# Layer-0 modulation: shift moved from the vector engine to matmuls, with wider weight loads and a reordered start phase

A Trainium2 kernel in raw Bass, reviewed for correctness before it was run.

## The reference

~~~python
import jax, jax.numpy as jnp
from jax import lax
import numpy as np
D_MODEL = 1024
BATCH = 1
SEQ = 2048
DEPTH = 2
EPS = 1e-6
GLA_HEADS = 4
GLA_DK = 64
GLA_DV = 128
GLA_GATE_RANK = 16
GLA_TAU = 16.0
GLA_CHUNK = 64
GLA_WIDTH = GLA_HEADS * GLA_DV
MLA_HEADS = 4
MLA_Q_RANK = 256
MLA_KV_RANK = 128
MLA_NOPE = 128
MLA_ROPE = 64
MLA_V = 128
MLA_QBLOCK = 128
MLA_WIDTH = MLA_HEADS * MLA_V
ROPE_THETA = 10000.0
SG_GROUPS = 8
SG_WIDTH = 2 * D_MODEL
SG_CHUNK = 128
N_EVEN = (DEPTH + 1) // 2
N_ODD = DEPTH // 2
EVEN_SPLITS = (GLA_HEADS * GLA_DK, GLA_HEADS * GLA_DK, GLA_WIDTH, GLA_GATE_RANK, GLA_GATE_RANK, GLA_WIDTH,
               MLA_Q_RANK, MLA_KV_RANK, MLA_ROPE, MLA_WIDTH)
EVEN_IN = sum(EVEN_SPLITS)
ODD_IN = 3 * SG_WIDTH
kernel_name = "hybrid_gla_mla_gmlp_encoder"
def _split(x, sizes):
    out, o = [], 0
    for s in sizes:
        out.append(x[..., o:o + s])
        o += s
    return out
def rms_norm(x, g):
    xf = x.astype(jnp.float32)
    y = xf * lax.rsqrt(jnp.mean(xf * xf, axis=-1, keepdims=True) + EPS)
    return (y * g.astype(jnp.float32)).astype(x.dtype)
def layer_norm(x, g, b):
    xf = x.astype(jnp.float32)
    mu = jnp.mean(xf, axis=-1, keepdims=True)
    var = jnp.mean(jnp.square(xf - mu), axis=-1, keepdims=True)
    y = (xf - mu) * lax.rsqrt(var + EPS)
    return (y * g.astype(jnp.float32) + b.astype(jnp.float32)).astype(x.dtype)
def apply_rope(x, cos, sin):
    x1, x2 = jnp.split(x, 2, axis=-1)
    return jnp.concatenate([x1 * cos - x2 * sin, x2 * cos + x1 * sin], axis=-1)
def gla_scan(q, k, v, g, strict):
    B, S, H, dk = q.shape
    dv = v.shape[-1]
    N = S // GLA_CHUNK
    def to_chunks(t):
        return t.reshape(B, N, GLA_CHUNK, H, t.shape[-1]).transpose(1, 0, 3, 2, 4)
    mask = jnp.tril(jnp.ones((GLA_CHUNK, GLA_CHUNK), bool), k=-1 if strict else 0)
    def step(state, inp):
        qc, kc, vc, gc = inp
        b = jnp.cumsum(gc, axis=2)
        diff = b[:, :, :, None, :] - b[:, :, None, :, :]
        decay = jnp.exp(jnp.where(mask[None, None, :, :, None], diff, -jnp.inf))
        att = jnp.einsum('bhid,bhjd,bhijd->bhij', qc, kc, decay)
        o = jnp.einsum('bhij,bhjv->bhiv', att, vc) + jnp.einsum('bhid,bhdv->bhiv', qc * jnp.exp(b), state)
        b_last = b[:, :, -1, :]
        state = jnp.exp(b_last)[..., None] * state + jnp.einsum(
            'bhjd,bhjv->bhdv', kc * jnp.exp(b_last[:, :, None, :] - b), vc)
        return state, o
    s0 = jnp.zeros((B, H, dk, dv), jnp.float32)
    _, outs = lax.scan(step, s0, (to_chunks(q), to_chunks(k), to_chunks(v), to_chunks(g)))
    return outs.transpose(1, 0, 3, 2, 4).reshape(B, S, H, dv)
def gla_branch(q, k, v, a_f, a_b, z, w2_f, b_f, w2_b, b_b, g_norm):
    B, S, _ = q.shape
    q = q.reshape(B, S, GLA_HEADS, GLA_DK) * (GLA_DK ** -0.5)
    k = k.reshape(B, S, GLA_HEADS, GLA_DK)
    v = v.reshape(B, S, GLA_HEADS, GLA_DV)
    g_f = (jax.nn.log_sigmoid((a_f @ w2_f + b_f).astype(jnp.float32)) / GLA_TAU).reshape(B, S, GLA_HEADS, GLA_DK)
    g_b = (jax.nn.log_sigmoid((a_b @ w2_b + b_b).astype(jnp.float32)) / GLA_TAU).reshape(B, S, GLA_HEADS, GLA_DK)
    o_f = gla_scan(q, k, v, g_f, False)
    flip = lambda t: jnp.flip(t, axis=1)
    o_b = flip(gla_scan(flip(q), flip(k), flip(v), flip(g_b), True))
    o = rms_norm((o_f + o_b).astype(z.dtype), g_norm).reshape(B, S, GLA_WIDTH)
    return o * jax.nn.silu(z)
def mla_branch(cq, ckv, kr, z, g_q, w_uq, g_kv, w_ukv, cos, sin):
    B, S, _ = cq.shape
    q = (rms_norm(cq, g_q) @ w_uq).reshape(B, S, MLA_HEADS, MLA_NOPE + MLA_ROPE)
    qn, qr = q[..., :MLA_NOPE], q[..., MLA_NOPE:]
    qr = apply_rope(qr, cos[:, :, None, :], sin[:, :, None, :])
    kv = (rms_norm(ckv, g_kv) @ w_ukv).reshape(B, S, MLA_HEADS, MLA_NOPE + MLA_V)
    kn, v = kv[..., :MLA_NOPE], kv[..., MLA_NOPE:]
    kr = apply_rope(kr, cos, sin)
    scale = (MLA_NOPE + MLA_ROPE) ** -0.5
    nb = S // MLA_QBLOCK
    qn_b = (qn * scale).reshape(B, nb, MLA_QBLOCK, MLA_HEADS, MLA_NOPE).transpose(1, 0, 2, 3, 4)
    qr_b = (qr * scale).reshape(B, nb, MLA_QBLOCK, MLA_HEADS, MLA_ROPE).transpose(1, 0, 2, 3, 4)
    def attend(blk):
        qn_i, qr_i = blk
        s = jnp.einsum('bqhd,bkhd->bhqk', qn_i, kn) + jnp.einsum('bqhr,bkr->bhqk', qr_i, kr)
        p = jax.nn.softmax(s.astype(jnp.float32), axis=-1).astype(v.dtype)
        return jnp.einsum('bhqk,bkhd->bqhd', p, v)
    o = lax.map(attend, (qn_b, qr_b))
    o = o.transpose(1, 0, 2, 3, 4).reshape(B, S, MLA_WIDTH)
    return o * jax.nn.silu(z)
def sgmlp_branch(p, g_ln, b_ln, w_s, b_s):
    B, S, _ = p.shape
    uv, z = p[..., :2 * SG_WIDTH], p[..., 2 * SG_WIDTH:]
    uv = jax.nn.gelu(uv, approximate=False)
    u, v = uv[..., :SG_WIDTH], uv[..., SG_WIDTH:]
    v = layer_norm(v, g_ln, b_ln)
    n = S // SG_CHUNK
    vc = v.reshape(B, n, SG_CHUNK, SG_GROUPS, SG_WIDTH // SG_GROUPS)
    mixed = jnp.einsum('gij,bnjgc->bnigc', w_s, vc) + b_s.T[:, :, None]
    return u * mixed.reshape(B, S, SG_WIDTH) * jax.nn.silu(z)
def setup_inputs(seed: int = 0) -> dict:
    key = jax.random.key(seed)
    ks = jax.random.split(key, 32)
    nrm = lambda k, shape, s: jax.random.normal(k, shape, jnp.float32) * s
    gain = lambda k, shape: 1.0 + nrm(k, shape, 0.02)
    D = D_MODEL
    x = nrm(ks[0], (BATCH, SEQ, D), 1.0)
    c = nrm(ks[1], (BATCH, D), 1.0)
    positions = jnp.arange(SEQ, dtype=jnp.int32)[None, :] + jax.random.randint(ks[2], (BATCH, 1), 0, 1024, jnp.int32)
    return {
        "x": x,
        "c": c,
        "positions": positions,
        "w_mod": nrm(ks[3], (DEPTH, D, 3 * D), 0.5 * D ** -0.5),
        "b_mod": nrm(ks[4], (DEPTH, 3 * D), 0.1),
        "g_pre": gain(ks[5], (DEPTH, D)),
        "g_post": gain(ks[6], (DEPTH, D)),
        "w_in_e": nrm(ks[7], (N_EVEN, D, EVEN_IN), D ** -0.5),
        "gla_w_gate_f": nrm(ks[8], (N_EVEN, GLA_GATE_RANK, GLA_HEADS * GLA_DK), GLA_GATE_RANK ** -0.5),
        "gla_b_gate_f": nrm(ks[9], (N_EVEN, GLA_HEADS * GLA_DK), 0.5),
        "gla_w_gate_b": nrm(ks[10], (N_EVEN, GLA_GATE_RANK, GLA_HEADS * GLA_DK), GLA_GATE_RANK ** -0.5),
        "gla_b_gate_b": nrm(ks[11], (N_EVEN, GLA_HEADS * GLA_DK), 0.5),
        "gla_g_norm": gain(ks[12], (N_EVEN, GLA_DV)),
        "mla_g_q": gain(ks[13], (N_EVEN, MLA_Q_RANK)),
        "mla_w_uq": nrm(ks[14], (N_EVEN, MLA_Q_RANK, MLA_HEADS * (MLA_NOPE + MLA_ROPE)), MLA_Q_RANK ** -0.5),
        "mla_g_kv": gain(ks[15], (N_EVEN, MLA_KV_RANK)),
        "mla_w_ukv": nrm(ks[16], (N_EVEN, MLA_KV_RANK, MLA_HEADS * (MLA_NOPE + MLA_V)), MLA_KV_RANK ** -0.5),
        "w_out_e": nrm(ks[17], (N_EVEN, GLA_WIDTH + MLA_WIDTH, D), (GLA_WIDTH + MLA_WIDTH) ** -0.5),
        "w_in_o": nrm(ks[18], (N_ODD, D, ODD_IN), D ** -0.5),
        "sg_g_norm": gain(ks[19], (N_ODD, SG_WIDTH)),
        "sg_b_norm": nrm(ks[20], (N_ODD, SG_WIDTH), 0.02),
        "sg_w_s": nrm(ks[21], (N_ODD, SG_GROUPS, SG_CHUNK, SG_CHUNK), SG_CHUNK ** -0.5),
        "sg_b_s": 1.0 + nrm(ks[22], (N_ODD, SG_GROUPS, SG_CHUNK), 0.1),
        "w_out_o": nrm(ks[23], (N_ODD, SG_WIDTH, D), SG_WIDTH ** -0.5),
    }
def reference(x, c, positions, w_mod, b_mod, g_pre, g_post, w_in_e, gla_w_gate_f, gla_b_gate_f,
              gla_w_gate_b, gla_b_gate_b, gla_g_norm, mla_g_q, mla_w_uq, mla_g_kv, mla_w_ukv, w_out_e,
              w_in_o, sg_g_norm, sg_b_norm, sg_w_s, sg_b_s, w_out_o):
    inv_freq = 1.0 / (ROPE_THETA ** (jnp.arange(0, MLA_ROPE, 2, dtype=jnp.float32) / MLA_ROPE))
    ang = positions.astype(jnp.float32)[..., None] * inv_freq
    cos, sin = jnp.cos(ang).astype(x.dtype), jnp.sin(ang).astype(x.dtype)
    c_act = jax.nn.silu(c)
    for l in range(DEPTH):
        mod = c_act @ w_mod[l] + b_mod[l]
        shift, scale, gate = jnp.split(mod[:, None, :], 3, axis=-1)
        h = rms_norm(x, g_pre[l]) * (1.0 + scale) + shift
        if l % 2 == 0:
            e = l // 2
            (gq, gk, gv, ga_f, ga_b, gz, cq, ckv, kr, mz) = _split(h @ w_in_e[e], EVEN_SPLITS)
            o_a = gla_branch(gq, gk, gv, ga_f, ga_b, gz, gla_w_gate_f[e], gla_b_gate_f[e],
                             gla_w_gate_b[e], gla_b_gate_b[e], gla_g_norm[e])
            o_b = mla_branch(cq, ckv, kr, mz, mla_g_q[e], mla_w_uq[e], mla_g_kv[e], mla_w_ukv[e], cos, sin)
            y = jnp.concatenate([o_a, o_b], axis=-1) @ w_out_e[e]
        else:
            o = l // 2
            y = sgmlp_branch(h @ w_in_o[o], sg_g_norm[o], sg_b_norm[o], sg_w_s[o], sg_b_s[o]) @ w_out_o[o]
        x = x + gate * rms_norm(y, g_post[l])
    return x
_drawn_inputs = setup_inputs
def setup_inputs(seed=0):
    import zlib
    import numpy as np
    out = dict(_drawn_inputs(seed))
    spreads = {}
    factors = {'g_pre': 3.381,
     'g_post': 6.079,
     'gla_g_norm': 8.0,
     'mla_g_q': 8.0,
     'mla_g_kv': 8.0,
     'sg_g_norm': 8.0,
     'sg_b_norm': 8.0,
     'sg_b_s': 2.708}
    for name, (base, spread) in spreads.items():
        noise = np.random.default_rng([zlib.crc32(name.encode()), seed]).standard_normal(out[name].shape)
        drawn = base * np.exp(spread * noise) if base else spread * noise
        out[name] = __import__('jax').numpy.asarray(drawn.astype(out[name].dtype))
    for name, factor in factors.items():
        out[name] = (out[name] * factor).astype(out[name].dtype)
    return out
~~~

## The kernel before

This version passed the check below.

Parts that the change does not touch are left out, as marked.

~~~python
from contextlib import ExitStack
import numpy as np
import concourse.bass as bass
from concourse import mybir
F32 = mybir.dt.float32
F32R = mybir.dt.float32r
I32 = mybir.dt.int32
ALU = mybir.AluOpType
ACT = mybir.ActivationFunctionType
AX = mybir.AxisListType.X
ds = bass.ds
P = 128
D = 1024
S = 2048
KD = D // P
NT = S // P
NB = S // 512
EPS = 1e-6
TAU = 16.0
GH, DK, DV, RANK = 4, 64, 128, 16
MH, NOPE, ROPE, MV = 4, 128, 64, 128
QR, KVR = 256, 128
SGW = 2048
CT = SGW // P
SG_G = 8
LEVELS = [64, 32, 16, 8, 4, 2, 1]
NLV = len(LEVELS)
SM_SCALE = float(NOPE + ROPE) ** -0.5
O_GQ, O_GK, O_GV = 0, 256, 512
O_GA, O_GZ = 1024, 1056
O_CQ, O_CKV, O_KR, O_MZ = 1568, 1824, 1952, 2016
T_GA, T_GK, T_GQ, T_GV, T_CQ, T_CKV, T_GZ, T_MZ = 0, 1, 2, 5, 9, 11, 12, 16
O_RKR = 2 * RANK
N_TILES = 20
NPAIR = N_TILES // 2
C_ID, C_MASK = 0, P
HB = P // 2
C_INVF = C_MASK + NLV * HB
C_N = C_INVF + 3
def emit(nc, a, out):
    def scratch(name, shape):
        return nc.dram_tensor(name, shape, F32, kind="Internal").ap()
# ... lines 43 to 51 left out
    with ExitStack() as ctx:
        def sem(name):
            return ctx.enter_context(nc.semaphore(name))
        def at(name, off, shape, dt=F32):
            return nc.alloc_sbuf_tensor_at(name, shape, dt, offset=off)
        K = 1024
# ... lines 58 to 60 left out
        mod_a = at("mod_a", base + 1024, [P, 2, KD])
        mod_b = at("mod_b", base + 1088, [P, 2, KD])
        cvec = at("cvec", base + 1152, [P, KD])
        gpre = at("gpre", base + 1184, [P, 2, KD])
        small = at("small", base + 1248, [P, 80])
# ... lines 66 to 72 left out
        X0 = H0 + 128 * K
        macc0 = at("macc0", H0 + 36 * K, [P, 2, 2 * D])
        mw0 = at("mw0", H0 + 4 * K, [P, 4, 2 * D])
        whi0 = at("whi0", X0, [P, 2, KD, P], F32R)
        wlo0 = at("wlo0", X0 + 8 * K, [P, 2, KD, P], F32R)
# ... lines 78 to 83 left out
        nt1 = at("nt1", X0 + 58 * K, [P, 4, 512])
        junk1 = at("junk1", X0 + 66 * K, [P, D])
        wraw1 = at("wraw1", X0 + 58 * K, [P, 2, D])
        whi1 = at("whi1", X0, [P, 2, KD, P], F32R)
        wlo1 = at("wlo1", X0 + 8 * K, [P, 2, KD, P], F32R)
        W0, W1 = (wraw0, whi0, wlo0), (wraw1, whi1, wlo1)
        PS = ctx.enter_context(nc.psum_tensor("PS", [P, 8, 512], F32))
        s_const = sem("s_const")
        s_set = sem("s_set")
        s_csl = sem("s_csl")
        def const_load(sp):
            sp.dma_start(cvec[:, :], a["cvec"]).then_inc(s_const, 16)
            sp.dma_start(ident[:, :], a["cst"][:, C_ID:C_ID + P]).then_inc(s_const, 16)
            sp.dma_start(gpre[:, :, :], a["gpre"]).then_inc(s_const, 16)
        def const_pool(pool):
            pool.memset(ones[:, :], 1.0).then_inc(s_set, 1)
            pool.memset(negh[:, :], -0.5).then_inc(s_set, 1)
            pool.memset(zero[:, :], 0.0).then_inc(s_set, 1)
            pool.memset(eps, EPS).then_inc(s_set, 1)
        def const_act(act):
            act.wait_ge(s_const, 48)
            act.activation(cvec[:, :], cvec[:, :], ACT.Silu).then_inc(s_csl, 1)
        s_gp = sem("s_gp")
        s_mw = [sem("s_mw%d" % j) for j in range(4)]
        s_mz = sem("s_mz")
        s_macc = sem("s_macc")
        s_mps = sem("s_mps")
        s_mod = sem("s_mod")
        def mod_rows(sp):
            sp.wait_ge(s_mz, 1)
            sp.dma_start(macc0[0:1, :, 0:D], a["bmod"][0:1, 0:2 * D].rearrange("o (h d) -> o h d", h=2)).then_inc(s_gp, 16)
        def gate_rows(sp):
            for l in range(2):
                sp.dma_start(gate[:, l, :], a["gpost"][l:l + 1, :].broadcast_to([P, D])).then_inc(s_gp, 16)
        def mod_load(sp, n):
            half, k = n // KD, n % KD
            if n >= 4:
                sp.wait_ge(s_macc, n - 3)
            sp.dma_start(mw0[:, n % 4, 0:D], a["wmod"][0, k * P:(k + 1) * P, half * D:(half + 1) * D]).then_inc(s_mw[n % 4], 16)
        def mod_start(dve):
            dve.memset(macc0[:, :, 0:D], 0.0).then_inc(s_mz, 1)
        def mod_sum(dve, n):
            half, k = n // KD, n % KD
            dve.wait_ge(s_mw[n % 4], 16 * (n // 4 + 1))
            if n:
                dve.wait_ge(s_macc, n)
            acc = macc0[:, half, 0:D]
            dve.scalar_tensor_tensor(acc, mw0[:, n % 4, 0:D], cvec[:, k:k + 1], acc, ALU.mult, ALU.add).then_inc(s_macc, 1)
        def mod_cols(pe, acc, half):
            for k in range(KD):
                j = half * KD + k
                mm = pe.matmul(PS[:, 0, j:j + 1], acc[:, k * P:(k + 1) * P], ones[:, 0:1], start=True, stop=True)
            return mm
        def mod_pe(pe):
            pe.wait_ge(s_set, 1)
            for half in range(2):
                pe.wait_ge(s_macc, KD * (half + 1))
                mm = mod_cols(pe, macc0[:, half, 0:D], half)
            mm.then_inc(s_mps, 1)
        def mod_end(dve, l):
            dve.wait_ge(s_mps, l + 1)
            dve.scalar_tensor_tensor(mod_a[:, l, :], PS[:, 0, KD:2 * KD], 1.0, gpre[:, l, :], ALU.add, ALU.mult
                                     ).then_inc(s_mod, 1)
            dve.tensor_copy(mod_b[:, l, :], PS[:, 0, 0:KD]).then_inc(s_mod, 1)
        s_x = [sem("s_x0"), sem("s_x1")]
        s_sq = sem("s_sq")
        s_rs = sem("s_rs")
        s_xn = sem("s_xn")
        s_tp = sem("s_tp")
        s_hh = sem("s_hh")
        s_hl = sem("s_hl")
        def x_tile(g, t):
            return xt[:, g % 2, t, :] if g < 4 else (xt4 if g == 4 else xt5)[:, t, :]
        def norm_load(sp, l, groups):
            src = a["x"] if l == 0 else x1
            for g in groups:
                q = g % 4
                if l == 0 and g >= 2:
                    sp.wait_ge(s_tp, 8 * (g - 1))
                if g >= 6:
                    sp.wait_ge(s_tp, 8 * g)
                if l:
                    for u in range(2):
                        sp.wait_ge(s_ost[u], 32 * (q + 1))
                dst = xt[:, g % 2, :, :] if l == 0 else (xt4 if g == 4 else xt5)[:, :, :]
                sp.dma_start(dst, src[q * 512:(q + 1) * 512, :].rearrange("(t p) d -> p t d", p=P)
                             ).then_inc(s_x[g % 2], 16)
        s_h32 = [sem("s_h32a"), sem("s_h32d")]
# ... lines 172 to 188 left out
        def norm_act(act, m):
            l, (k, b) = m // 32, h_block(m)
            if m % 32 == 0:
                act.wait_ge(s_mod, 2 * l + 2)
            if k % 2 == 0:
                act.wait_ge(s_tp, m + 1)
                if m >= 4:
                    act.wait_ge(s_hl, m - 3)
                act.activation(nt(l)[:, m % 4, :], PS[:, h_bank(m), :], ACT.Identity, bias=mod_b[:, l, k:k + 1],
                               scale=mod_a[:, l, k:k + 1]).then_inc(s_h32[0], 1)
                act.activation(hTh[:, k, b], PS[:, h_bank(m), :], ACT.Identity, bias=mod_b[:, l, k:k + 1],
                               scale=mod_a[:, l, k:k + 1]).then_inc(s_hh, 1)
            else:
# ... lines 202 to 217 left out
        def norm_dve(dve, g):
            l = g // 4
            for m in range(8 * g, 8 * g + 8, 2):
                k = (m + 1) % 8
                dve.wait_ge(s_tp, m + 2)
                if m % 32 == 0:
                    dve.wait_ge(s_mod, 2 * l + 2)
                if m >= 4:
                    dve.wait_ge(s_hl, m - 2)
                dve.tensor_scalar(nt(l)[:, (m + 1) % 4, :], PS[:, h_bank(m + 1), :], mod_a[:, l, k:k + 1], mod_b[:, l, k:k + 1],
                                  ALU.mult, ALU.add).then_inc(s_h32[1], 1)
                for n in (m, m + 1):
# ... lines 230 to 232 left out
                    dve.tensor_tensor(hTl[:, k, b], nt(l)[:, n % 4, :], hTh[:, k, b].bitcast(F32), ALU.subtract
                                      ).then_inc(s_hl, 1)
        def norm_pe(pe, m):
            g, k = m // 8, m % 8
            if k == 0:
# ... lines 238 to 273 left out
        NBLK = 4 * N_TILES
        BLOCKS = [(j % 2, j // 2) for j in range(8)] + [(j // 4, j % 4) for j in range(8, NBLK)]
        def proj_load(sp, g):
            tile_load(sp, "wT", g, g // 2, g % 2, W0)
        def proj_split(pool, g):
# ... lines 279 to 281 left out
        def proj_store(sp, j):
            g, tb = BLOCKS[j]
            sp.wait_ge(s_pev, j + 1)
            sp.dma_start(projT[g, :, tb * 512:(tb + 1) * 512], pev[:, j % 2, :]).then_inc(s_pst[j % 2], 16)
        def proj_evict(act, j):
            g, tb = BLOCKS[j]
            act.wait_ge(s_pb, 9 + j)
            if j >= 2:
                act.wait_ge(s_pst[j % 2], 16 * (j // 2))
            act.activation(pev[:, j % 2, :], PS[:, j % 2, :], ACT.Silu if g >= T_GZ else ACT.Copy).then_inc(s_pev, 1)
        def proj_block(pe, j):
            g, tb = BLOCKS[j]
            if tb == 0:
                pe.wait_ge(s_wlo, g + 3)
            if j >= 2:
                pe.wait_ge(s_pev, j - 1)
            tile_block(pe, g % 2, tb, j % 2, W0, 8 * tb if j < 8 else None)
        def first_split_act(act, g):
            act.wait_ge(s_wr[g], 16)
            act.activation(whi0[:, g, :, :].rearrange("p k c -> p (k c)"), wraw0[:, g, :], ACT.Copy).then_inc(s_whi, 1)
        def first_split_dve(dve, g):
            dve.wait_ge(s_whi, g + 1)
            dve.tensor_tensor(wlo0[:, g, :, :].rearrange("p k c -> p (k c)"), wraw0[:, g, :],
                              whi0[:, g, :, :].rearrange("p k c -> p (k c)").bitcast(F32), ALU.subtract).then_inc(s_wlo, 1)
        MOD_CUT = 12
        def start_sp(sp):
            const_load(sp)
            mod_rows(sp)
            norm_load(sp, 0, (0,))
            for n in range(MOD_CUT):
                mod_load(sp, n)
            for g in range(2):
                proj_load(sp, g)
            for n in range(MOD_CUT, 2 * KD):
                mod_load(sp, n)
            norm_load(sp, 0, (1,))
            sp.wait_ge(s_macc, 2 * KD)
            gate_rows(sp)
            norm_load(sp, 0, (2,))
            for g in range(2, 4):
                proj_load(sp, g)
            norm_load(sp, 0, (3,))
            for j in range(8):
                proj_store(sp, j)
        def start_act(act):
            norm_act_front(act, 0)
            for g in range(2):
                first_split_act(act, g)
            for m in range(8):
                norm_act(act, m)
            norm_act_front(act, 1)
            for g in range(1, 4):
                proj_evict(act, 2 * g - 2)
                proj_evict(act, 2 * g - 1)
                for k in range(8):
                    norm_act(act, 8 * g + k)
                if g < 3:
                    norm_act_front(act, g + 1)
            proj_evict(act, 6)
            proj_evict(act, 7)
        def start_dve(dve):
            mod_start(dve)
            dve.wait_ge(s_csl, 1)
            dve.wait_ge(s_gp, 16)
            for n in range(2 * KD):
                mod_sum(dve, n)
                if n == 4:
                    norm_dve_scale(dve, 0)
                if n == MOD_CUT:
                    first_split_dve(dve, 0)
                if n == MOD_CUT + 1:
                    first_split_dve(dve, 1)
            mod_end(dve, 0)
            norm_dve(dve, 0)
            for g in range(1, 4):
                norm_dve_scale(dve, g)
                norm_dve(dve, g)
        def start_pool(pool):
            pool.wait_ge(s_const, 48)
            for g in range(4):
                norm_pool_front(pool, g)
        def start_pe(pe):
            pe.wait_ge(s_const, 48)
            for m in range(6):
                norm_pe(pe, m)
            mod_pe(pe)
            for m in range(6, 8):
                norm_pe(pe, m)
            for j in range(8):
                proj_block(pe, j)
                if j % 2 and j < 7:
                    for k in range(8):
                        norm_pe(pe, 4 * j + 4 + k)
        gb2 = at("gb2", X0 + 69 * K, [P, 4])
        ggn = at("ggn", X0 + 69 * K + 32, [P, 1])
        gtot = at("gtot", X0 + 69 * K + 64, [P, 4, NT])
        gtots = at("gtots", X0 + 69 * K + 320, [P, 4, NT])
        ga = at("ga", X0 + 24 * K, [2 * RANK, S])
        gt1 = at("gt1", X0 + 32 * K, [P, 2, 512])
        greset = at("greset", X0 + 36 * K, [P, 512])
        gw2 = at("gw2", X0 + 38 * K, [2 * RANK, 4 * P])
        gt2 = at("gt2", X0 + 60 * K, [P, 2, 512])
        gcum = at("gcum", X0 + 64 * K, [P, 2, 512])
        s_gc = sem("s_gc")
        s_gm = sem("s_gm")
        s_gl = sem("s_gl")
        s_ga = sem("s_ga")
        s_gmin = sem("s_gmin")
        s_gcum = sem("s_gcum")
        s_gtot = sem("s_gtot")
        s_gst = sem("s_gst")
        NG = 8
        UNITS = [(n, 2 * half + u) for n in (2, 3, 0, 1) for half in range(2) for u in range(2)]
# ... lines 395 to 407 left out
        def gates_pe(pe, i):
# ... lines 409 to 413 left out
            for u in range(2):
                n, tb = UNITS[2 * i + u]
                pe.matmul(PS[:, 2 + 2 * (i % 2) + u, :], gw2[:, n * P:(n + 1) * P], ga[:, tb * 512:(tb + 1) * 512],
                          start=True, stop=True).then_inc(s_gl, 1)
        def gates_act(act, i):
            n = UNITS[2 * i][0]
# ... lines 420 to 488 left out
        NU = 2 * NT
# ... lines 490 to 541 left out
        def level_pe(pe, y):
# ... lines 543 to 548 left out
            for l in range(NLV + 1):
                o = (l - 1) % (NLV + 1) * HB
                for b in range(2):
                    mine = slice(HB * b, HB * b + HB)
                    its = slice(HB * (1 - b), HB * (2 - b)) if l == 0 else mine
                    for h in range(2):
                        r = slice(DK * h, DK * h + DK)
                        kk = xa[r, p, 0, l, mine] if l < NLV else l_kq[r, t % 2 * 2 + p, 0, mine]
                        qq = xa[r, p, 1, l, its] if l < NLV else l_kq[r, t % 2 * 2 + p, 1, its]
                        mm = pe.matmul(PS[mine, 2 + 2 * p + h, o:o + HB], kk, qq, start=True, stop=True)
            mm.then_inc(s_mlv, 1)
        def level_sums(dve, y):
# ... lines 561 to 668 left out
        def back_contribution(pe, n):
# ... lines 670 to 673 left out
            for h in range(GH):
                r = slice(DK * (h % 2), DK * (h % 2) + DK)
                mm = pe.matmul(PS[r, 6, (2 + h // 2) * DV:(3 + h // 2) * DV], kfT[:, h * DK:(h + 1) * DK],
                               vv[:, h * DV:(h + 1) * DV], start=True, stop=True)
            mm.then_inc(s_bc, 1)
        Y_BACK = NU - NT
        def proj_sp(sp):
            gates_load(sp)
            for i in range(NG):
                j = 8 + i
                if j % 4 == 0:
                    proj_load(sp, j // 4 + 2)
                proj_store(sp, j)
                if i:
                    gates_store(sp, i - 1)
            proj_load(sp, 6)
            proj_store(sp, 8 + NG)
            gates_store(sp, NG - 1)
# ... lines 692 to 695 left out
            for y in range(NU):
                j, n = 17 + 2 * y, y - Y_BACK
                if y and y % 2 == 0 and j // 4 + 2 < N_TILES:
                    proj_load(sp, j // 4 + 2)
                if 0 <= n < NT - 1:
                    back_store_s(sp, n)
# ... lines 702 to 914 left out
        Q_COL = {1: 0, 3: 1, 4: 4, 5: 6, 6: 2, 7: 5, 8: 7, 9: 3}
        Q_ORD = {n: o for o, n in enumerate(Q_COL)}
        NOPE_USE, ROT_USE, SWAP_USE = (1, 3, 6, 9), (4, 7), (5, 8)
        LAT_USES = {1: ((0,), (1,)), 2: ((2, 3), (4,)), 3: ((5,), (6, 7)), 4: ((8,), (9,))}
        N_ANG = 11
        POS_AT = {3: 2, 7: 3}
# ... lines 921 to 1132 left out
        def lat_pe(pe, t, part):
# ... lines 1134 to 1136 left out
            for n in LAT_USES[ph][part]:
# ... lines 1138 to 1148 left out
                if n == 0:
                    pe.wait_ge(s_psq, 2 * tb + 2)
                    for u in range(4):
                        tok = slice(u * P, (u + 1) * P)
                        for k in range(2):
                            pe.matmul(bank[:, u:u + 1], sqq[:, k, tok], ones[:, 0:1], start=(k == 0), stop=(k == 1))
                        mm = pe.matmul(bank[:, 4 + u:5 + u], sqk[:, tok], ones[:, 0:1], start=True, stop=True)
                    mm.then_inc(s_pss, 1)
                elif n == 2:
                    pe.wait_ge(s_pk, tb + 1)
                    for u in range(4):
                        mm = pe.matmul(bank[:, u * P:(u + 1) * P], rq2[:, 1, 4 * tb + u:4 * tb + u + 1].broadcast_to([P, P]),
                                       ident[:, :], start=True, stop=True)
                    mm.then_inc(s_prb, 1)
                else:
# ... lines 1164 to 1357 left out
        def main_pe(pe):
# ... lines 1359 to 1368 left out
            def contribution(t):
# ... lines 1370 to 1374 left out
                for h in range(GH):
                    r = slice(DK * (h % 2), DK * (h % 2) + DK)
                    mm = pe.matmul(PS[r, 7, h // 2 * DV:(h // 2 + 1) * DV], m_kT[t % 2][:, h * DK:(h + 1) * DK],
                                   vals[:, h * DV:(h + 1) * DV], start=True, stop=True)
                mm.then_inc(s_mc, 1)
            def outputs(t):
# ... lines 1381 to 1391 left out
                for h in range(GH):
                    o = PS[:, o_bank(t), h * P:(h + 1) * P]
                    back = m_vs[s][:, (GH + h // 2) * DV:(GH + 1 + h // 2) * DV] if t else st[:, (NT - 1) % 2, h // 2, :]
                    pe.matmul(o, vals[:, h * DV:(h + 1) * DV], attT[s][:, h, :], start=True, stop=False)
                    pe.matmul(o, m_st[:, t % 2, h // 2, :], qf[t % 2][:, 0, h, :], start=False, stop=False)
                    mm = pe.matmul(o, back, qf[t % 2][:, 1, h, :], start=False, stop=True)
                mm.then_inc(s_mo, 1)
            def sums(t):
# ... lines 1400 to 1405 left out
                for h in range(GH):
                    mm = pe.matmul(PS[:, n_bank(t), h:h + 1], osq[:, h * P:(h + 1) * P], ones[:, 0:1], start=True, stop=True)
                mm.then_inc(s_mss, 1)
            def spread(t):
                pe.wait_ge(s_mrr, 2 * t + 2)
                for h in range(GH):
                    mm = pe.matmul(PS[:, n_bank(t), h * P:(h + 1) * P], ocol[:, t % 2, h:h + 1].broadcast_to([P, P]), ident[:, :],
                                   start=True, stop=True)
                mm.then_inc(s_mrb, 1)
            turn(0)
# ... lines 1416 to 1458 left out
        def piece_pe(pe, n):
            if n >= 2:
                pe.wait_ge(s_kl, n - 1)
            bank, tok = PS[:, 6 + n % 2, :], slice(n * P, (n + 1) * P)
            pe.matmul(bank, ckh[:, tok], wvh[:, :], start=True, stop=False)
            pe.matmul(bank, ckl[:, tok], wvh[:, :], start=False, stop=False)
            pe.matmul(bank, ckh[:, tok], wvl[:, :], start=False, stop=True).then_inc(s_kp, 1)
        def piece_act(act, n):
            act.wait_ge(s_kp, n + 1)
# ... lines 1468 to 1488 left out
        s_oa, E_oa = s_bk, NT
        s_mlg = sem("s_mlg")
        s_rb = sem("s_rb")
        s_rz = sem("s_rz")
        s_ast = sem("s_ast")
        NP_ = NT // 2
        def heads(eng, step):
            for h in range(MH):
                step(h, 0)
                with eng.Fori(1, NP_) as i:
                    step(h, i)
        def mod1_start(pool):
            for u in range(2):
                pool.wait_ge(s_qn[u], 32 * NB)
                pool.wait_ge(s_qr[u], 64 * NB)
            pool.wait_ge(s_sin, E_sin + 3 * NB)
            pool.memset(macc1[:, :], 0.0).then_inc(s_mz, 1)
            pool.memset(maccg[:, :], 0.0).then_inc(s_mz, 1)
        def mod1_rows(sp):
            sp.wait_ge(s_mz, 3)
            sp.dma_start(macc1[0:1, :], a["bmod"][1:2, :]).then_inc(s_gp, 16)
            sp.dma_start(maccg[0:1, :], a["bmod"][0:1, 2 * D:]).then_inc(s_gp, 16)
        def mod1_load(sp, h, i, u):
            l, c = (0, 2 * D + u * 512) if h == MH - 1 else (1, (2 * h + u) * 512)
            sp.wait_ge(s_macc, i * 2 + (h * NT + u + 2 * KD - 1))
            sp.dma_start(mw1[:, u, :], a["wmod"][l:l + 1, ds(i * P, P), c:c + 512].rearrange("a p f -> (a p) f")).then_inc(s_mw[u], 16)
        def mod1_sum(dve, h, i, u):
            acc = maccg[:, u * 512:(u + 1) * 512] if h == MH - 1 else macc1[:, (2 * h + u) * 512:(2 * h + u + 1) * 512]
            dve.wait_ge(s_mw[u], i * 16 + 16 * (h * NP_ + KD // 2 + 1))
            dve.wait_ge(s_macc, i * 2 + (h * NT + u + 2 * KD - 1))
            if h == 0 and isinstance(i, int) and i == 0 and u == 0:
                dve.wait_ge(s_gp, 80)
            dve.scalar_tensor_tensor(acc, mw1[:, u, :], cvec[:, ds(i, 1)], acc, ALU.mult, ALU.add).then_inc(s_macc, 1)
        def mod1_pe(pe):
            pe.wait_ge(s_macc, 2 * KD + MH * NT)
            for half in range(2):
                mod_cols(pe, macc1[:, half * D:(half + 1) * D], half)
            for bank, src in ((1, macc1[:, 2 * D:2 * D + 512]), (2, macc1[:, 2 * D + 512:]), (3, maccg[:, 0:512])):
                mm = pe.matmul(PS[:, bank, :], ones[:, :], src, start=True, stop=True)
            mm.then_inc(s_mps, 1)
        def mod1_last(pe):
            pe.matmul(PS[:, 4, :], ones[:, :], maccg[:, 512:], start=True, stop=True).then_inc(s_mps, 1)
        def mod1_end(dve):
            mod_end(dve, 1)
            for bank, m, j in ((1, 1, 0), (2, 1, 1), (3, 0, 0), (4, 0, 1)):
                g = gate[:, m, j * 512:(j + 1) * 512]
                if bank == 4:
                    dve.wait_ge(s_mps, 3)
                dve.tensor_tensor(g, PS[:, bank, :], g, ALU.mult).then_inc(s_mod, 1)
        def attn_pe(pe):
            def scores(h, N, u, banks):
                pe.wait_ge(s_q, N * 3 + 9)
                for b in banks:
                    pe.wait_ge(s_exp, N * 4 + b + 1)
                    o, c = PS[:, b, :], blk(b)
                    pe.matmul(o, qsl[:, u, 0, :], ckh[:, c], start=True, stop=False)
                    pe.matmul(o, qsl[:, u, 0, :], ckl[:, c], start=False, stop=False)
                    pe.matmul(o, qsl[:, u, 1, :], ckh[:, c], start=False, stop=False)
                    pe.matmul(o, qsl[:, u, 2, :], krh[:, c], start=False, stop=False)
                    pe.matmul(o, qsl[:, u, 2, :], krl[:, c], start=False, stop=True).then_inc(s_S, 1)
            def turn(N, u, c):
                pe.wait_ge(s_exp, N * 4 + c + 5)
# ... lines 1551 to 1555 left out
            def shares(I):
                pe.wait_ge(s_dg, I * 6 + 12)
                pe.wait_ge(s_rz, I + 1)
                both = ones[:, :].bitcast(F32R)
                pe.matmul(PS[:, 7, 0:2 * P], both, dgh[:, :, :].rearrange("p u c -> p (u c)"), start=True, stop=False)
                pe.matmul(PS[:, 7, 0:2 * P], both, dgl[:, :, :].rearrange("p u c -> p (u c)"), start=False, stop=True
                          ).then_inc(s_rb, 1)
            def values(h, I, c):
# ... lines 1564 to 1573 left out
            def step(h, i):
                I = i + h * NP_
# ... lines 1576 to 1578 left out
                for u in range(2):
                    N = i * 2 + (h * NT + u)
# ... lines 1581 to 1631 left out
            for p in range(2):
                for c in (2 * p, 2 * p + 1):
                    turn(MH * NT - 1, 1, c)
                if p:
                    mod1_pe(pe)
                    shares(MH * NP_ - 1)
                values(MH - 1, MH * NP_ - 1, 2 * p)
                if p:
                    mod1_last(pe)
                values(MH - 1, MH * NP_ - 1, 2 * p + 1)
        def attn_act(act):
            def exps(N, i, u, b):
# ... lines 1644 to 1653 left out
            def step(h, i):
                I = i + h * NP_
                opening = h == 0 and isinstance(i, int) and i == 0
                for u in range(2):
                    N = i * 2 + (h * NT + u)
# ... lines 1659 to 1693 left out
            for c in range(4):
                his(MH * NT - 1, MH * NP_ - 1, 1, c)
        def attn_dve(dve):
            def maximum(N, i, u, b):
                dve.wait_ge(s_S, N * 4 + b + 9)
                dve.tensor_reduce(mx4[:, u, b:b + 1], PS[:, b, :], AX, ALU.max).then_inc(s_nm, 1)
                if b == 3:
                    dve.wait_ge(s_nm, N * 6 + 4)
                    dve.tensor_reduce(mx1[:, u:u + 1], mx4[:, u, :], AX, ALU.max).then_inc(s_nm, 1)
                    dve.wait_ge(s_nm, N * 6 + 5)
                    dve.tensor_scalar(nm[:, u:u + 1], mx1[:, u:u + 1], rq2[:, 0, ds(i * 2 + u, 1)], -1.0, ALU.mult, ALU.mult
                                      ).then_inc(s_nm, 1)
            def sums(N, u):
                dve.wait_ge(s_exp, N * 4 + 8)
                dve.wait_ge(s_dg, N * 3 + 1)
                dve.tensor_reduce(rsm[:, u:u + 1], rs4[:, u, :], AX, ALU.add).then_inc(s_rinv, 1)
                dve.wait_ge(s_rinv, N * 2 + 1)
                dve.reciprocal(rinv[:, u:u + 1], rsm[:, u:u + 1]).then_inc(s_rinv, 1)
# ... lines 1712 to 1728 left out
            def step(h, i):
                I = i + h * NP_
                opening = h == 0 and isinstance(i, int) and i == 0
                for u in range(2):
                    N = i * 2 + (h * NT + u)
# ... lines 1734 to 1771 left out
            for c in range(4):
                los(MH * NT - 1, 1, c)
            shared(MH * NP_ - 1)
            mod1_end(dve)
            outs(MH * NP_ - 1)
        def query_split(pool, N, I, u, used=True):
            pool.wait_ge(s_qi[u], I * 16 + 16)
            if used:
# ... lines 1780 to 1788 left out
        def attn_pool(pool):
# ... lines 1790 to 1800 left out
            mod1_start(pool)
            with pool.Fori(0, MH * NP_ - 1) as I:
                for u in range(2):
                    diagonal(I * 2 + u, I, u)
                    split(I * 2 + 2 + u, I + 1, u)
            for u in range(2):
                diagonal(MH * NT - 2 + u, MH * NP_ - 1, u)
        def attn_sp(sp):
            for u in range(2):
# ... lines 1810 to 1822 left out
            def step(h, i, last):
                I = i + h * NP_
# ... lines 1825 to 1830 left out
                elif h:
                    store(h - 1, NP_ - 1, I - 1)
                gates(h, i, I)
            mod1_rows(sp)
            for h in range(MH):
                step(h, 0, False)
                with sp.Fori(1, NP_ - (h == MH - 1)) as i:
                    step(h, i, False)
            step(MH - 1, NP_ - 1, True)
            def last_store():
                store(MH - 1, NP_ - 1, MH * NP_ - 1)
                sp.wait_ge(s_ast, 16 * MH * NP_ + 16)
            return last_store
        OK = (KD, CT)
        O_G = 4
        OF = (2, 1)
        OX = (H0 + 64 * K, X0)
        OL = (24, 32)
        O_W = [dict(h=at("ow_h%d" % l, H0, [P, OK[l], D], F32R), lo=at("ow_l%d" % l, H0 + OK[l] * 4 * K, [P, OK[l], D], F32R),
# ... lines 1850 to 1866 left out
        s_ok = sem("s_ok")
        s_om = sem("s_om")
        s_osq = sem("s_osq")
        s_or = sem("s_or")
        s_oz = sem("s_oz")
        s_ost = [sem("s_ost0"), sem("s_ost1")]
        def o_c(l, k):
            return OK[0] * l + k
        def o_f(l, t):
            return (OK[0] + NT - O_G) * l + OK[l] + t - O_G
        def tile_loop(eng, step, last=NT):
            with eng.Fori(O_G // 2 + 1, last // 2) as i:
                for u in range(2):
                    step(i * 2 + u, i, u)
        def out_sp(sp, l, out, between=None, before=None, after=None):
            feat, res, w, o = (mixT, sgT)[l], (a["x"], x1)[l], a[("woe", "woo")[l]], O_W[l]
            def fetch_f(t, u):
                sp.dma_start(o["f"][:, u % OF[l], :, :], feat[:, :, ds(t * P, P)].rearrange("k p c -> p k c")
                             ).then_inc(s_of[u], 16)
            if l == 0:
                sp.wait_ge(s_kp, NT)
            for k in range(2):
                sp.dma_start(o["wr"][:, k, :], w[k]).then_inc(s_owr[k], 16)
            if l == 0:
                sp.wait_ge(s_macc, 2 * KD + MH * NT)
            for k in range(OK[l]):
                c = o_c(l, k)
                if k == 2 and before:
                    before()
                if l and k == 5:
                    sp.wait_ge(s_uz, E_uz + 4 * CT + 4)
                    sp.wait_ge(s_ust, E_ust + 16 * CT + 1)
                    fetch_f(4, 0)
                if k >= 2:
                    sp.wait_ge(s_owl, c - 1)
                    sp.wait_ge(s_ofl, o_f(l, O_G) - OK[l] + k - 1)
                    sp.dma_start(o["wr"][:, c % 2, :], w[k]).then_inc(s_owr[c % 2], 16)
                if l:
                    sp.wait_ge(s_ust, E_ust + 16 * k + 17)
                sp.dma_start(o["gr"][:, c % 2, :], feat[k, :, 0:512]).then_inc(s_owr[c % 2], 16)
            def load_f(t, u):
                sp.wait_ge(s_ofl, o_f(l, t) + 1 - OF[l])
                fetch_f(t, u)
            def load_x(t, u):
                sp.wait_ge(s_oz, (NT * l + t) * 2 + 2)
                sp.dma_start(o["x"][:, u, :], res[ds(t * P, P), :]).then_inc(s_ox[u], 16)
            def store(t, u):
                sp.wait_ge(s_oz, (NT * l + t) * 2 + 6)
                sp.dma_start(out[ds(t * P, P), :], o["y"][:, u, :]).then_inc(s_ost[u], 16)
# ... lines 1916 to 2046 left out
        def out_pe(pe, l):
            w = O_W[l]
            if l == 0:
                pe.wait_ge(s_mod, 8)
            for k in range(OK[l]):
                c = o_c(l, k)
                pe.wait_ge(s_owl, c + 1)
                pe.wait_ge(s_ofl, o_f(l, O_G) - OK[l] + k + 1)
                for t in range(O_G):
                    if l == 0 and k == 0 and t == 3:
                        pe.wait_ge(s_oa, MH * NP_ * 2 + (E_oa + 3))
                    if l and k == 0 and t < 2:
                        pe.wait_ge(s_uz, E_uz + 4 * CT + 2 + 2 * t)
                    tok = slice(t * P, (t + 1) * P)
                    for half in range(2):
                        o, f = PS[:, 2 * t + half, :], slice(half * 512, half * 512 + 512)
                        pe.matmul(o, w["gh"][:, c % 2, tok], w["h"][:, k, f], start=(k == 0), stop=False)
                        pe.matmul(o, w["gh"][:, c % 2, tok], w["lo"][:, k, f], start=False, stop=False)
# ... lines 2065 to 2071 left out
            def tile(t, u):
# ... lines 2073 to 2078 left out
                for k in range(OK[l]):
                    for half in range(2):
                        o, c = PS[:, 4 * u + half, :], slice(half * 512, half * 512 + 512)
                        pe.matmul(o, w["fh"][:, u, k, :], w["h"][:, k, c], start=(k == 0), stop=False)
                        pe.matmul(o, w["fh"][:, u, k, :], w["lo"][:, k, c], start=False, stop=False)
# ... lines 2084 to 2090 left out
        NV = SGW // 512
# ... lines 2092 to 2108 left out
        def v_load(sp, n):
            if isinstance(n, int) and n == 0:
                sp.wait_ge(s_mod, 8)
            else:
                sp.wait_ge(s_vlo, n * KD)
# ... lines 2114 to 2213 left out
        def v_pe(pe):
# ... lines 2215 to 2233 left out
            for m in range(32, 48):
                norm_pe(pe, m)
            for t in range(NT):
                if t % 4 == 0:
                    pe.wait_ge(s_hl, 8 * (t // 4 + 5))
                tile(0, t)
                if t in (3, 7):
                    g = t // 4 + 6
                    for m in range(8 * g, 8 * g + 8):
                        norm_pe(pe, m)
            last(0)
            with pe.Fori(1, NV) as n:
# ... lines 2246 to 2329 left out
        def uz_dve(dve):
# ... lines 2331 to 2335 left out
            def pair(grp):
                for half in range(2):
                    c = grp * 2 + half
                    last = isinstance(c, int) and half == 1
                    g = ds(grp * P, P)
                    dve.wait_ge(s_ume, E_ume + c * 4 + 4)
# ... lines 2342 to 2367 left out
        def uz_pe(pe):
            pe.wait_ge(s_uc, E_uc + 16)
            for j in range(2):
                mm = pe.matmul(PS[:, 4 + j, :], ones[:, :], sw[:, j * 512:(j + 1) * 512], start=True, stop=True)
            mm.then_inc(s_us, 1)
            pe.wait_ge(s_vev, NV * NT + 2)
            with pe.Fori(0, CT // 2) as grp:
                for half in range(2):
                    c = grp * 2 + half
                    pe.wait_ge(s_wlo, c * 2 + N_TILES + 3)
                    for tb in range(NB):
                        pe.wait_ge(s_uz, E_uz + c * 4 + tb + 1)
                        tile_block(pe, 0, tb, tb, W1)
                    for t in range(NT):
# ... lines 2382 to 2384 left out
                        mm = pe.matmul(PS[:, 4 + t // 4, t % 4 * P:t % 4 * P + P], vm[:, t, :], sw[:, ds(grp * P, P)],
                                       start=True, stop=True)
                        if t % 4 == 3:
                            mm.then_inc(s_um, 1)
# ... lines 2389 to 2410 left out
        def _(pool):
            const_pool(pool)
            pool.sem_inc(s_wlo, 2)
            pool.wait_ge(s_set, 4)
            start_pool(pool)
            proj_pool(pool)
# ... lines 2417 to 2473 left out
def lay_out(x, c, positions, w_mod, b_mod, g_pre, g_post, w_in_e, gla_w_gate_f, gla_b_gate_f,
# ... lines 2475 to 2500 left out
    cst = np.concatenate([np.eye(P, dtype=f)] + [m.astype(f) for m in masks] +
                         [np.tile(inv, 4)[:, None], np.where(r(P) % ROPE < ROPE // 2, -1, 1).astype(f)[:, None],
# ... lines 2503 to 2518 left out
def kernel(**inputs):
# ... lines 2520 to 2525 left out
    a = {n: nc.dram_tensor(n, v.shape, _mybir.dt.from_np(v.dtype), kind="ExternalInput").ap() for n, v in arrays.items()}
    out = nc.dram_tensor("out", (S, D), F32, kind="ExternalOutput").ap()
# ... lines 2528 to 2531 left out
~~~

## The change

The start of the kernel is held up by sixteen vector-engine multiply-adds that build layer 0's shift and scale. The change loads each row block of `w_mod` once with both halves. The vector engine keeps only the scale half, while the tensor engine multiplies the shift half directly by `cvec`. The eight shift partials sit side by side in PSUM bank 0, are reduced once and are added to the bias columns. Weight loads, first splits and transposes are reordered around the shorter chain, and later counts on `s_macc` and `s_mw` are rebased.

~~~diff
--- before.py
+++ after.py
@@ -104,8 +104,9 @@
             act.wait_ge(s_const, 48)
             act.activation(cvec[:, :], cvec[:, :], ACT.Silu).then_inc(s_csl, 1)
         s_gp = sem("s_gp")
         s_mw = [sem("s_mw%d" % j) for j in range(4)]
+        s_msh, E_msh = s_csl, 1
         s_mz = sem("s_mz")
         s_macc = sem("s_macc")
         s_mps = sem("s_mps")
         s_mod = sem("s_mod")
@@ -114,38 +115,54 @@
             sp.dma_start(macc0[0:1, :, 0:D], a["bmod"][0:1, 0:2 * D].rearrange("o (h d) -> o h d", h=2)).then_inc(s_gp, 16)
         def gate_rows(sp):
             for l in range(2):
                 sp.dma_start(gate[:, l, :], a["gpost"][l:l + 1, :].broadcast_to([P, D])).then_inc(s_gp, 16)
-        def mod_load(sp, n):
-            half, k = n // KD, n % KD
-            if n >= 4:
-                sp.wait_ge(s_macc, n - 3)
-            sp.dma_start(mw0[:, n % 4, 0:D], a["wmod"][0, k * P:(k + 1) * P, half * D:(half + 1) * D]).then_inc(s_mw[n % 4], 16)
+        def mod_load(sp, k):
+            if k >= 4:
+                sp.wait_ge(s_macc, k - 3)
+                sp.wait_ge(s_msh, E_msh + k - 3)
+            sp.dma_start(mw0[:, k % 4, :], a["wmod"][0, k * P:(k + 1) * P, 0:2 * D]).then_inc(s_mw[k % 4], 16)
         def mod_start(dve):
             dve.memset(macc0[:, :, 0:D], 0.0).then_inc(s_mz, 1)
-        def mod_sum(dve, n):
-            half, k = n // KD, n % KD
-            dve.wait_ge(s_mw[n % 4], 16 * (n // 4 + 1))
-            if n:
-                dve.wait_ge(s_macc, n)
-            acc = macc0[:, half, 0:D]
-            dve.scalar_tensor_tensor(acc, mw0[:, n % 4, 0:D], cvec[:, k:k + 1], acc, ALU.mult, ALU.add).then_inc(s_macc, 1)
+        def mod_sum(dve, k):
+            dve.wait_ge(s_mw[k % 4], 16 * (k // 4 + 1))
+            if k:
+                dve.wait_ge(s_macc, k)
+            acc = macc0[:, 1, 0:D]
+            dve.scalar_tensor_tensor(acc, mw0[:, k % 4, D:2 * D], cvec[:, k:k + 1], acc, ALU.mult, ALU.add).then_inc(s_macc, 1)
         def mod_cols(pe, acc, half):
             for k in range(KD):
                 j = half * KD + k
                 mm = pe.matmul(PS[:, 0, j:j + 1], acc[:, k * P:(k + 1) * P], ones[:, 0:1], start=True, stop=True)
             return mm
+        def shift_row(pe):
+            pe.wait_ge(s_set, 1)
+            pe.wait_ge(s_gp, 16)
+            mod_cols(pe, macc0[:, 0, 0:D], 0)
+        def shift_cols(pe, k):
+            if k == 0:
+                pe.wait_ge(s_csl, 1)
+            pe.wait_ge(s_mw[k % 4], 16 * (k // 4 + 1))
+            for q in range(KD):
+                j = (k + 2) * KD + q
+                mm = pe.matmul(PS[:, 0, j:j + 1], mw0[:, k % 4, q * P:(q + 1) * P], cvec[:, k:k + 1], start=True, stop=True)
+            mm.then_inc(s_msh, 1)
         def mod_pe(pe):
-            pe.wait_ge(s_set, 1)
-            for half in range(2):
-                pe.wait_ge(s_macc, KD * (half + 1))
-                mm = mod_cols(pe, macc0[:, half, 0:D], half)
+            pe.wait_ge(s_macc, KD)
+            mm = mod_cols(pe, macc0[:, 1, 0:D], 1)
             mm.then_inc(s_mps, 1)
         def mod_end(dve, l):
             dve.wait_ge(s_mps, l + 1)
             dve.scalar_tensor_tensor(mod_a[:, l, :], PS[:, 0, KD:2 * KD], 1.0, gpre[:, l, :], ALU.add, ALU.mult
                                      ).then_inc(s_mod, 1)
-            dve.tensor_copy(mod_b[:, l, :], PS[:, 0, 0:KD]).then_inc(s_mod, 1)
+            if l:
+                dve.tensor_copy(mod_b[:, l, :], PS[:, 0, 0:KD]).then_inc(s_mod, 1)
+            else:
+                dve.tensor_tensor(mod_b[:, l, :], mod_b[:, l, :], PS[:, 0, 0:KD], ALU.add).then_inc(s_mod, 1)
+        def shift_sum(dve):
+            dve.wait_ge(s_msh, E_msh + KD)
+            dve.tensor_reduce(mod_b[:, 0, :], PS[:, 0, 2 * KD:(KD + 2) * KD].rearrange("p (k q) -> p q k", q=KD), AX, ALU.add
+                              ).then_inc(s_msh, 1)
         s_x = [sem("s_x0"), sem("s_x1")]
         s_sq = sem("s_sq")
         s_rs = sem("s_rs")
         s_xn = sem("s_xn")
@@ -302,21 +319,21 @@
         def first_split_dve(dve, g):
             dve.wait_ge(s_whi, g + 1)
             dve.tensor_tensor(wlo0[:, g, :, :].rearrange("p k c -> p (k c)"), wraw0[:, g, :],
                               whi0[:, g, :, :].rearrange("p k c -> p (k c)").bitcast(F32), ALU.subtract).then_inc(s_wlo, 1)
-        MOD_CUT = 12
+        MOD_CUT = 6
         def start_sp(sp):
             const_load(sp)
             mod_rows(sp)
             norm_load(sp, 0, (0,))
-            for n in range(MOD_CUT):
-                mod_load(sp, n)
-            for g in range(2):
-                proj_load(sp, g)
-            for n in range(MOD_CUT, 2 * KD):
-                mod_load(sp, n)
+            for k in range(MOD_CUT):
+                mod_load(sp, k)
+            proj_load(sp, 0)
+            for k in range(MOD_CUT, KD):
+                mod_load(sp, k)
+            proj_load(sp, 1)
             norm_load(sp, 0, (1,))
-            sp.wait_ge(s_macc, 2 * KD)
+            sp.wait_ge(s_macc, KD)
             gate_rows(sp)
             norm_load(sp, 0, (2,))
             for g in range(2, 4):
                 proj_load(sp, g)
@@ -324,12 +341,12 @@
             for j in range(8):
                 proj_store(sp, j)
         def start_act(act):
             norm_act_front(act, 0)
-            for g in range(2):
-                first_split_act(act, g)
+            first_split_act(act, 0)
             for m in range(8):
                 norm_act(act, m)
+            first_split_act(act, 1)
             norm_act_front(act, 1)
             for g in range(1, 4):
                 proj_evict(act, 2 * g - 2)
                 proj_evict(act, 2 * g - 1)
@@ -342,18 +359,19 @@
         def start_dve(dve):
             mod_start(dve)
             dve.wait_ge(s_csl, 1)
             dve.wait_ge(s_gp, 16)
-            for n in range(2 * KD):
-                mod_sum(dve, n)
-                if n == 4:
+            for k in range(KD):
+                mod_sum(dve, k)
+                if k == 2:
                     norm_dve_scale(dve, 0)
-                if n == MOD_CUT:
+                if k == KD - 2:
                     first_split_dve(dve, 0)
-                if n == MOD_CUT + 1:
-                    first_split_dve(dve, 1)
+            shift_sum(dve)
+            dve.wait_ge(s_msh, E_msh + KD + 1)
             mod_end(dve, 0)
             norm_dve(dve, 0)
+            first_split_dve(dve, 1)
             for g in range(1, 4):
                 norm_dve_scale(dve, g)
                 norm_dve(dve, g)
         def start_pool(pool):
@@ -361,10 +379,17 @@
             for g in range(4):
                 norm_pool_front(pool, g)
         def start_pe(pe):
             pe.wait_ge(s_const, 48)
-            for m in range(6):
+            shift_row(pe)
+            for k in range(KD // 2):
+                shift_cols(pe, k)
+            for k in range(KD // 2, KD - 1):
+                m = 2 * (k - KD // 2)
                 norm_pe(pe, m)
+                norm_pe(pe, m + 1)
+                shift_cols(pe, k)
+            shift_cols(pe, KD - 1)
             mod_pe(pe)
             for m in range(6, 8):
                 norm_pe(pe, m)
             for j in range(8):
@@ -1509,19 +1534,19 @@
             sp.dma_start(macc1[0:1, :], a["bmod"][1:2, :]).then_inc(s_gp, 16)
             sp.dma_start(maccg[0:1, :], a["bmod"][0:1, 2 * D:]).then_inc(s_gp, 16)
         def mod1_load(sp, h, i, u):
             l, c = (0, 2 * D + u * 512) if h == MH - 1 else (1, (2 * h + u) * 512)
-            sp.wait_ge(s_macc, i * 2 + (h * NT + u + 2 * KD - 1))
+            sp.wait_ge(s_macc, i * 2 + (h * NT + u + KD - 1))
             sp.dma_start(mw1[:, u, :], a["wmod"][l:l + 1, ds(i * P, P), c:c + 512].rearrange("a p f -> (a p) f")).then_inc(s_mw[u], 16)
         def mod1_sum(dve, h, i, u):
             acc = maccg[:, u * 512:(u + 1) * 512] if h == MH - 1 else macc1[:, (2 * h + u) * 512:(2 * h + u + 1) * 512]
-            dve.wait_ge(s_mw[u], i * 16 + 16 * (h * NP_ + KD // 2 + 1))
-            dve.wait_ge(s_macc, i * 2 + (h * NT + u + 2 * KD - 1))
+            dve.wait_ge(s_mw[u], i * 16 + 16 * (h * NP_ + KD // 4 + 1))
+            dve.wait_ge(s_macc, i * 2 + (h * NT + u + KD - 1))
             if h == 0 and isinstance(i, int) and i == 0 and u == 0:
                 dve.wait_ge(s_gp, 80)
             dve.scalar_tensor_tensor(acc, mw1[:, u, :], cvec[:, ds(i, 1)], acc, ALU.mult, ALU.add).then_inc(s_macc, 1)
         def mod1_pe(pe):
-            pe.wait_ge(s_macc, 2 * KD + MH * NT)
+            pe.wait_ge(s_macc, KD + MH * NT)
             for half in range(2):
                 mod_cols(pe, macc1[:, half * D:(half + 1) * D], half)
             for bank, src in ((1, macc1[:, 2 * D:2 * D + 512]), (2, macc1[:, 2 * D + 512:]), (3, maccg[:, 0:512])):
                 mm = pe.matmul(PS[:, bank, :], ones[:, :], src, start=True, stop=True)
@@ -1887,9 +1912,9 @@
                 sp.wait_ge(s_kp, NT)
             for k in range(2):
                 sp.dma_start(o["wr"][:, k, :], w[k]).then_inc(s_owr[k], 16)
             if l == 0:
-                sp.wait_ge(s_macc, 2 * KD + MH * NT)
+                sp.wait_ge(s_macc, KD + MH * NT)
             for k in range(OK[l]):
                 c = o_c(l, k)
                 if k == 2 and before:
                     before()
~~~

## The check

The check is the build for the chip, then a run in the instruction-level simulator with its race detector on. The run must end, and the outputs must be finite and agree with the reference within bounds. The ways it can end:

A. it passes
B. a data race: two accesses to the same memory (SBUF, PSUM or DRAM) that nothing orders, a PSUM bank conflict among them
C. a semaphore race: a wait that different increments can meet, or an increment or clear that is not ordered with a wait and can change what the wait sees
D. deadlock or hang: instructions wait on each other for ever, whether the build finds the cycle, the simulator stops, or the run times out
E. NaN or inf turns up in an output or on the way
F. wrong values: finite, but they differ from the reference by more than the check allows
G. a read of memory that was never written or still holds another tile's data, or an access out of bounds
H. the build refuses the kernel: no space, an operand or instruction that the hardware rules do not allow, or a check of the builder such as low-precision accumulation
I. the chip stops the program with an error

## The review, before the run

**PSUM bank 0 (least trusted place).** The bank now has three column ranges.
- `shift_row` writes columns 0–7.
- `mod_pe` writes columns 8–15.
- `shift_cols` writes 16–79, since `j = (k + 2) * KD + q`.

The vector engine reads 16–79 in `shift_sum` and 0–15 in `mod_end`. Every matmul has `start=True, stop=True`. A start clears written-bits across the bank but leaves the data, so the columns survive one another, as they did before.

The ordering at the end of the chain is the problem.
- The vector engine runs `mod_sum(7)`, which takes `s_macc` to 8. It then enters `shift_sum`, which waits only for `s_msh >= 9` and reads `PS[:, 0, 16:80]`.
- The tensor engine runs `shift_cols(7)`, which takes `s_msh` to 9. It then enters `mod_pe`, which waits only for `s_macc >= 8` and writes `PS[:, 0, 8:16]`.

`mod_pe` does not wait for the increment that `shift_sum` gives (`s_msh` = 10); only the vector engine waits for that. `shift_sum` does not wait for `s_mps`. Neither access is ordered before the other.

Both are released by the same pair of events, the last `mod_sum` and the last `shift_cols`. They therefore start nearly together whichever event comes second. The columns are disjoint, but bank and partitions are the same. The Trainium skill's page on PSUM says a TensorE write against a VectorE read in one bank and quadrant collides even at different columns. The old code had no such pair: both halves were written before `s_mps`, and only then did the vector engine read.

**`s_csl` reused as `s_msh`.** ACT gives 1. The tensor engine waits for 1 before its eight increments (2..9). The vector engine gives 10 after waiting for 9. All increments are chained. The SP waits are `1 + k - 3`, so 2..5 for k = 4..7, and each matches the tensor engine finishing the slot's last user. Safe in the code shown.

**`mw0` slots.** Eight loads go into four slots. Reuse waits for both readers: `s_macc >= k-3` and `s_msh >= E_msh + k - 3`. The tile was already declared `[P, 4, 2 * D]`, so the wider load fits: 32 KiB from H0+4K, ending where `macc0` begins. Overwriting by `hTh` follows `s_mod >= 2`, which follows every read.

**`s_mw`.** Slots 0 and 1 receive two loads each in layer 0, or 32. `mod1_sum` waits for `16 * (… + KD // 4 + 1)` = 48 at first. Correct.

**`s_macc`.** The layer-0 total is 8 and the final total is 8 + 64 = 72. `mod1_load`, `mod1_sum`, `mod1_pe` and `out_sp` all use `KD`. Correct.

**`s_gp`.** The tensor engine's wait for 16 precedes `gate_rows`, because SP passed `mod_load(7)`, which needs `s_msh >= 5`. No stray increment can meet it.

**`macc0`.** Half 0 holds zeros plus the bias row and is read after `s_gp >= 16`. `mod_sum` writes only half 1.

**Values.** `"p (k q) -> p q k"` matches the column formula, so the reduction sums over k. Output row p, column q is feature `q*P + p`, the layout that `mod_cols` gives. Shift is columns 0:D and scale D:2D. `mod_end` takes one PSUM operand per instruction. Everything stays fp32.

**Deadlock.**
- `norm_dve_scale(0)` after `mod_sum(2)` needs x group 0 and, of the weight loads, only the first three.
- `first_split_dve(0)` needs `proj_load(0)`, which SP issues after `mod_load(5)`.
- `first_split_dve(1)` follows `norm_dve(0)`. ACT reaches its half after `norm_act(7)` without needing that split.
- `proj_block(1)` waits for `s_wlo >= 4`, which then arrives. No cycle found.

The remaining doubt is whether the detector judges PSUM by bank or only by bytes. The check counts a bank conflict as a race, and these two accesses meet in time.

Chances: A 0.21, B 0.69, C 0.03, D 0.02, E 0.01, F 0.01, G 0.01, H 0.01, I 0.01.

Forecast: B.

## The result

The version failed with a data race.

~~~text
PsumBankConflict: PSUM bank conflict (core 0): DVE READ(PS) and the earlier PE WRITE(PS) both use PSUM bank 0, partitions 0-31, and nothing orders them: the earlier instruction is PE instruction #104 and engine DVE is only synchronized with PE instructions through #96. Two engines may not access one 2048-byte PSUM bank within the same 32-partition quadrant at the same time, reads included and whether or not their bytes overlap (here partitions 0-127 on PE and 0-127 on DVE): the bank is one single-ported RAM per partition and the hardware does not arbitrate. On trn2 the NEFF runs to completion and NRT reports TRAINIUM_NC_ERROR_TYPE_PSUM_COLLISION (NRT_EXEC_COMPLETED_WITH_ERR, code 1004), a colliding read can return corrupted data and a colliding Activation or DVE write is mostly dropped; measured for every pairing of a PE write, an Activation read or write and a DVE read or write in one block, clean across quadrants and across banks. Order the two with a semaphore wait, or put them on different banks. (neuron-cc's scheduler fences such pairs, in a pass concourse does not run; Tile serializes the accesses to each PSUM bank.)
Prior Instruction I-9669 :  PE Matmult out=[dt.float32@PS_set+15:[[4096, 128], [1, 1]]] in=[dt.float32@ones_50_set:[[128, 128], [1, 1]], dt.float32@macc0_61_set+2944:[[4096, 128], [1, 128]]] start_tensor_calc=True stop_tensor_calc=True tile_size=(128, 128) tile_position=(0, 0)  update:S[s_mps]++1
Current Instruction I-5696 : DVE TensorReduce wait:S[s_csl]>=9 out=[dt.float32@mod_b_52_set:[[16, 128], [1, 8]]] in=[dt.float32@PS_set+16:[[4096, 128], [1, 8], [8, 8]]] op=AluOpType.add axis=AxisListType.X  update:S[s_csl]++1
~~~

## The repair

A later version passed the same check. Against the failing version:

~~~diff
--- before.py
+++ after.py
@@ -137,36 +137,36 @@
         def shift_row(pe):
             pe.wait_ge(s_set, 1)
             pe.wait_ge(s_gp, 16)
             mod_cols(pe, macc0[:, 0, 0:D], 0)
         def shift_cols(pe, k):
             if k == 0:
                 pe.wait_ge(s_csl, 1)
             pe.wait_ge(s_mw[k % 4], 16 * (k // 4 + 1))
             for q in range(KD):
-                j = (k + 2) * KD + q
-                mm = pe.matmul(PS[:, 0, j:j + 1], mw0[:, k % 4, q * P:(q + 1) * P], cvec[:, k:k + 1], start=True, stop=True)
+                j = k * KD + q
+                mm = pe.matmul(PS[:, 1, j:j + 1], mw0[:, k % 4, q * P:(q + 1) * P], cvec[:, k:k + 1], start=True, stop=True)
             mm.then_inc(s_msh, 1)
         def mod_pe(pe):
             pe.wait_ge(s_macc, KD)
             mm = mod_cols(pe, macc0[:, 1, 0:D], 1)
             mm.then_inc(s_mps, 1)
         def mod_end(dve, l):
             dve.wait_ge(s_mps, l + 1)
             dve.scalar_tensor_tensor(mod_a[:, l, :], PS[:, 0, KD:2 * KD], 1.0, gpre[:, l, :], ALU.add, ALU.mult
                                      ).then_inc(s_mod, 1)
             if l:
                 dve.tensor_copy(mod_b[:, l, :], PS[:, 0, 0:KD]).then_inc(s_mod, 1)
             else:
                 dve.tensor_tensor(mod_b[:, l, :], mod_b[:, l, :], PS[:, 0, 0:KD], ALU.add).then_inc(s_mod, 1)
         def shift_sum(dve):
             dve.wait_ge(s_msh, E_msh + KD)
-            dve.tensor_reduce(mod_b[:, 0, :], PS[:, 0, 2 * KD:(KD + 2) * KD].rearrange("p (k q) -> p q k", q=KD), AX, ALU.add
+            dve.tensor_reduce(mod_b[:, 0, :], PS[:, 1, 0:KD * KD].rearrange("p (k q) -> p q k", q=KD), AX, ALU.add
                               ).then_inc(s_msh, 1)
         s_x = [sem("s_x0"), sem("s_x1")]
         s_sq = sem("s_sq")
         s_rs = sem("s_rs")
         s_xn = sem("s_xn")
         s_tp = sem("s_tp")
         s_hh = sem("s_hh")
         s_hl = sem("s_hl")
         def x_tile(g, t):
~~~

## Which parts matter

Each of these was run through the same check:

- only the part of the repair at lines 146 to 147 (from `j = (k + 2) * KD + q`) of the failing version: read memory that it had not written, or went out of bounds ("RuntimeError: Attempt to read data for psum tensor PS (id: 1) accessed memory that's uninitialized")
- only the part of the repair at lines 163 to 163 (from `dve.tensor_reduce(mod_b[:, 0, :], PS[:, 0, 2 * KD:(KD + 2) * KD].rearr`) of the failing version: read memory that it had not written, or went out of bounds ("RuntimeError: Attempt to read data for psum tensor PS (id: 1) accessed memory that's uninitialized")

## Why

**The fault.** The change gave PSUM bank 0 a reader and a writer that no semaphore orders. `shift_cols` put its partials in bank 0 with `j = (k + 2) * KD + q`, columns 16 to 79. `shift_sum` reduces them from `PS[:, 0, 2 * KD:(KD + 2) * KD]`. `mod_pe` writes the scale columns 8 to 15 of the same bank.

On PE the order is `shift_cols(7)`, then `mod_pe`, which waits only with `pe.wait_ge(s_macc, KD)`. On DVE the order is `mod_sum(7)`, then `shift_sum`, which waits only with `dve.wait_ge(s_msh, E_msh + KD)`, a count of 9.

- The wait for 9 orders the reduce after the last matmul of `shift_cols(7)`, and no later PE work.
- The wait for `s_macc` orders `mod_pe` after the last `mod_sum`, and not after the reduce that follows it on DVE.
- `dve.wait_ge(s_msh, E_msh + KD + 1)` makes only DVE wait for its own reduce.
- `dve.wait_ge(s_mps, l + 1)` in `mod_end` comes after the reduce.

**The message, counted out.** DVE is synchronized with PE "through #96" and the conflicting write is "#104". The increment that takes `s_csl` (alias `s_msh`) to 9 sits on the last matmul of `shift_cols(7)`, so that is #96. `mod_cols` in `mod_pe` issues eight matmuls, which are #97 to #104.

The printed write agrees. Its output is `PS_set+15`, so j = 8 + 7 = 15. Its input is `macc0_61_set+2944`, which is 2048 for half 1 plus 7 × 128. It updates `s_mps`. The read starts at `PS_set+16`. The columns are disjoint, and the message says the rule holds "whether or not their bytes overlap".

**The repair.** `j = k * KD + q` with `PS[:, 1, j:j + 1]` moves the partials to bank 1, columns 0 to 63. The reduce moves to `PS[:, 1, 0:KD * KD]`. The rearrangement and the values stay the same.

The reduce and `mod_pe` then use different banks, which removes the conflict rather than hiding it. DVE's later bank 0 reads in `mod_end` already wait for `s_mps`.

No conflict on bank 1 is visible in the lines shown. Its next visible PE writer is `proj_block(1)`, which waits for `s_wlo` at 4. That count needs `first_split_dve(1)`, which DVE issues after `shift_sum`.

**The parts.** Both parts are needed.

- With only the writes moved, the reduce reads columns 16 to 79 of bank 0, which the printed lines no longer write before it.
- With only the read moved, it reads columns 0 to 63 of bank 1, which nothing shown has filled.
- Each run ended with "accessed memory that's uninitialized". The two parts form one change, and the repair contains nothing unrelated.

**Not settled.** Making `shift_sum` also wait for `s_mps` at 1, or `mod_pe` wait for `s_msh` at 10, would order the pair while staying in bank 0. Neither was run. With only the writes moved, the bank 0 read is still unordered with `mod_pe`. That run reported the uninitialised read and does not show whether the conflict check would also have fired. The bodies of `norm_pe` and `h_bank` are left out, so only the passing run speaks for the banks they use.

## On a chip

Yes, if the two accesses overlap in time. The Trainium skill's page on PSUM says that a TensorE write and a VectorE read in one bank and quadrant are not arbitrated, that the run ends with status 1004 and that the read can return wrong data, which here would corrupt the layer-0 shift in `mod_b`. The tool message says the same; how often the two would overlap on a chip in this kernel was not run.

## The review in hindsight

The review was right, in both the letter and the pair of instructions. The step that decided it was to list the column ranges of bank 0 by writer and reader, and then ask which wait on each side names the other: "`mod_pe` does not wait for the increment that `shift_sum` gives (`s_msh` = 10)" and "`shift_sum` does not wait for `s_mps`". It did not let disjoint columns close the question.

Its further argument, from the releasing events, that the accesses "meet in time" was not needed for the letter. The message rests on missing order ("nothing orders them"), so the two absent waits were enough. The doubt it left open, bank or bytes, is settled by the tool's wording.

## What to carry to other kernels

When a change adds a second use to a PSUM bank, list every engine's accesses to that bank and check each cross-engine pair for a wait, even where the columns differ. A wait on a producer's semaphore covers that engine only up to the increment; matmuls that the engine issues afterwards into the same bank are not ordered by that wait. Moving the new data to another bank cures this only if writer and reader move together, and the new bank's earlier and later users must be ordered too.
